# Two-block hybrid network: attention, delta rule, RWKV scan, projections and feed-forward

A Trainium2 kernel in Tile, and a series of changes to it. Each change is traced through the code, then its result is given.

The kernel runs a first block (`mixers`, `w_out1`, `ffn`) and then two layers of a second block, in which `interleave` alternates the steps of `rwkv` with those of `project_rest` and `attention`. Eight PSUM banks are allocated once; `K.bank` hands out column ranges of them in turn from a map such as `FIRST` or `SECOND`, and matmul results are evacuated by the Scalar and Vector engines. Dense products split each fp32 operand into `hi` and `lo` float32r parts, with weights loaded by sync-queue DMAs into small rings of tiles. `tri_inverse` inverts the 64-row triangular blocks that the delta rule and the RWKV scan need, starting from 16-row blocks. Tile orders conflicting accesses and grants slots per tag, while left-side and right-side pools open and close around the phases.

## The inputs

The reference program's inputs, by name, type and shape:

~~~text
x: float32 [1, 1024, 1024]
w_in: float32 [1, 1024, 3592]
conv_w: float32 [1, 4, 1536]
a_log: float32 [1, 4]
dt_bias: float32 [1, 4]
onorm_g: float32 [1, 128]
rel_bias: float32 [32, 8]
w_out: float32 [1, 1024, 1024]
g_mix_pre: float32 [1, 1024]
g_mix_post: float32 [1, 1024]
w_gate: float32 [1, 1024, 2816]
w_up: float32 [1, 1024, 2816]
w_down: float32 [1, 2816, 1024]
g_ffn_pre: float32 [1, 1024]
g_ffn_post: float32 [1, 1024]
c_2: float32 [1, 1024]
ctx_2: float32 [1, 256, 1024]
c_ctx_2: float32 [1024]
w_mod_2: float32 [2, 1024, 3072]
b_mod_2: float32 [2, 3072]
w_in_2: float32 [2, 1024, 3712]
w_out_2: float32 [2, 1024, 1024]
rwkv_conv_2: float32 [2, 3, 1280]
decay_w0_2: float32 [2, 2, 384]
decay_w2_2: float32 [2, 2, 32, 384]
iclr_a0_2: float32 [2, 2, 384]
iclr_a2_2: float32 [2, 2, 32, 384]
rwkv_k_k_2: float32 [2, 384]
rwkv_k_a_2: float32 [2, 384]
rwkv_r_k_2: float32 [2, 6, 64]
rwkv_gn_g_2: float32 [2, 384]
rwkv_gn_b_2: float32 [2, 384]
gqa_q_norm_2: float32 [2, 64]
gqa_k_norm_2: float32 [2, 64]
na_rpb_2: float32 [2, 4, 15, 31]
ln_g_2: float32 [2, 1024]
ln_b_2: float32 [2, 1024]
~~~

## The kernel

This version passes the check below. Parts that the changes do not touch are left out, as marked.

~~~python
import math
from contextlib import ExitStack
import numpy as np
import concourse.bass as bass
import concourse.tile as tile
import concourse.bacc as bacc
from concourse.bass_utils import run_bass_kernel_spmd
from concourse import mybir
F32 = mybir.dt.float32
F32R = mybir.dt.float32r
BF16 = mybir.dt.bfloat16
AF = mybir.ActivationFunctionType
ALU = mybir.AluOpType
AX = mybir.AxisListType
PSUM = bass.MemoryType.PSUM
DRAM = bass.MemoryType.DRAM
NEG = -1.0e30
FULL = [[(b, 0, 512)] for b in range(8)]
DENSE = {"mm": FULL[0] + FULL[1], "a": FULL[2] + FULL[3], "r": FULL[4] + FULL[5] + FULL[6]}
WOUT = {"mm": FULL[0] + FULL[1] + FULL[2] + FULL[3], "r": FULL[4] + FULL[5] + FULL[6]}
ATT = {"a": FULL[2], "t": FULL[3], "pv": FULL[4]}
PROJ = {**ATT, "mm": FULL[0] + FULL[1], "r": FULL[5] + FULL[6] + FULL[7]}
FIRST = {**ATT, "mm": FULL[0], "r": FULL[0], "o": FULL[1], "g": FULL[5], "h": [(6, 0, 256), (6, 256, 512)],
         "s": FULL[7]}
SECOND = {**ATT, "f": FULL[2] + FULL[3] + FULL[4], "mm": FULL[0] + FULL[1], "h": [(5, 0, 256), (6, 0, 256), (5, 256, 512), (6, 0, 256)], "z": [(6, 256, 384), (6, 384, 512)],
          "s": [(7, 0, 128), (7, 128, 256)], "py": [(7, 256, 512)]}
class Consts:
    def __init__(self):
        self.parts, self.pos, self.n = [], {}, 0
    def add(self, name, a):
        a = np.asarray(a, np.float32).reshape(128, -1)
        self.pos[name] = (self.n, a.shape[1])
        self.parts.append(a)
        self.n += a.shape[1]
    def array(self):
        return np.ascontiguousarray(np.concatenate(self.parts, axis=1))
def shape_constants():
# ... lines 38 to 43 left out
    for d in range(2):
        r, q = (j, t) if d == 0 else (t, j)
        M = (r > q) & (r // 32 == q // 32) & (r // 16 != q // 16)
        c.add(f"im{d}", -(M | (r == q)).astype(np.float32))
# ... lines 48 to 61 left out
class K:
    def __init__(self, tc, cst_ap, pos, pool, ps, dp):
        self.tc, self.nc, self.pos, self.cpool, self.ps, self.dp = tc, tc.nc, pos, pool, ps, dp
        n = cst_ap.shape[1]
        self.cst = pool.tile([128, n], F32, name="cst")
        self.nc.sync.dma_start(self.cst, cst_ap)
        self.neghalf = pool.tile([128, 1], F32, name="neghalf")
        self.nc.gpsimd.memset(self.neghalf, -0.5)
        self.ones = pool.tile([128, 64], F32, name="ones")
        self.nc.gpsimd.memset(self.ones, 1.0)
        self.zero = pool.tile([128, 1], F32, name="zero")
        self.nc.gpsimd.memset(self.zero, 0.0)
        self.flip = 0
        self.turn, self.places = {}, DENSE
        self.banks = [ps.tile([128, 512], F32, name=f"bank{i}") for i in range(8)]
    def c(self, name):
        o, n = self.pos[name]
        return self.cst[:, o:o + n]
    @property
    def ident(self):
        return self.c("ident")
    def bank(self, shape, tag):
        places = self.places[tag]
        i = self.turn.get(tag, 0)
        self.turn[tag] = i + 1
        b, c0, c1 = places[i % len(places)]
        n = math.prod(shape[1:])
        assert n <= c1 - c0, (shape, tag)
        v = self.banks[b][:shape[0], c0:c0 + n]
        if len(shape) > 2:
            names = " ".join(f"a{j}" for j in range(1, len(shape)))
            v = v.rearrange(f"p ({names}) -> p {names}", **{f"a{j}": shape[j] for j in range(1, len(shape))})
        return v
    def clear(self, tag):
        for b, c0, c1 in self.places[tag]:
            self.nc.vector.memset(self.banks[b][:, c0:c1], 0.0)
    def copy(self, out, in_, scale=None):
        self.flip ^= 1
        if self.flip:
            if scale is None:
                self.nc.scalar.copy(out, in_)
            else:
                self.nc.scalar.activation(out, in_, AF.Copy, scale=scale)
        elif scale is None:
            self.nc.vector.tensor_copy(out, in_)
        else:
            self.nc.vector.tensor_scalar(out, in_, scale, None, ALU.mult)
# ... lines 109 to 115 left out
    def flip64(self, out, in_, so, si):
# ... lines 117 to 119 left out
        else:
            nc.tensor.matmul(out[so], lhsT=in_[si], rhs=self.ident[si, si], start=True, stop=True)
    def split(self, hi, lo, raw, eng=None):
        self.nc.scalar.copy(hi, raw)
        (eng or self.nc.gpsimd).tensor_tensor(lo, raw, hi.bitcast(F32), ALU.subtract)
        return hi, lo
    def stack(self, out, raw, lo):
        self.nc.scalar.copy(out, raw)
        self.nc.gpsimd.tensor_tensor(out[lo], raw[lo], out[lo].bitcast(F32), ALU.subtract)
class Halves:
    def __init__(self, kt=8):
        self.kt, self.parts = kt, []
    def add(self, pool, name, t0, n):
        self.parts.append((t0, n, [pool.tile([128, self.kt, n], F32R, name=f"{name}{i}") for i in range(2)]))
# ... lines 134 to 137 left out
class Dense:
    def __init__(self, k, pools, rpool, width=256, raws=1):
        self.k, self.pools, self.rpool, self.width, self.raws, self.turn = k, pools, rpool, width, raws, 0
    def load(self, segs, kt=8, width=None, pool=None):
        width = width or self.width
        nc = self.k.nc
        i = "" if pool else self.turn % len(self.pools)
        if not pool:
            self.turn += 1
            pool = self.pools[i]
        hi = pool.tile([128, kt, width], F32R, tag=f"whi{i}", name="whi", bufs=1)
        lo = pool.tile([128, kt, width], F32R, tag=f"wlo{i}", name="wlo", bufs=1)
        for ap, c0 in segs:
            n = ap.shape[1]
            rw = min(128, width) if kt == 8 else width // 2
            for a in range(0, n, rw):
                m = min(rw, n - a)
                raw = self.rpool.tile([128, kt, rw], F32, tag="wraw", name="wraw", bufs=self.raws)[:, :, :m]
                nc.sync.dma_start(raw, ap[:, a:a + m].rearrange("(k p) n -> p k n", p=128))
                c = slice(c0 + a, c0 + a + m)
                self.k.split(hi[:, :, c], lo[:, :, c], raw)
        return hi, lo
    def product(self, p, lhs, rhs):
        nc = self.k.nc
        n = len(lhs)
        for kk in range(n):
# ... lines 164 to 166 left out
            nc.tensor.matmul(p, lhsT=ll, rhs=rh, start=False, stop=kk == n - 1)
    def chan(self, w, c0, hT, toks, evict, tag="mm"):
        kt = hT.kt
        for t0, n in toks:
# ... lines 171 to 173 left out
            evict(p, t0, n)
    def tok(self, w, c0, n, hT, t0, evict=None, tag="mm", p=None):
        kt = hT.kt
        if p is None:
# ... lines 178 to 180 left out
        if evict is not None:
            evict(p)
def interleave(streams):
    live = [[g, n, 0.0] for g, n in streams]
    while live:
        for s in list(live):
            s[2] += s[1]
            while s[2] >= 1.0:
                s[2] -= 1.0
                try:
                    next(s[0])
                except StopIteration:
                    live.remove(s)
                    break
def row_bc(ap, n):
    return bass.AP(tensor=ap.tensor, offset=ap.offset, ap=[[0, 128], [1, n]])
def custom(ap, off, dims):
    return bass.AP(tensor=ap.tensor, offset=ap.offset + off, ap=[list(ap.ap[0])] + [list(d) for d in dims])
def tri_inverse(k, pool, At, dirs, tag, bufs=2, keep=2, copies=2, eng=None, out=None):
    nc = k.nc
    eng = eng or nc.vector
    def new(nm, shape=(128, 4, 64), bufs=bufs):
        return pool.tile(list(shape), F32, tag=tag + nm, name=tag + nm, bufs=bufs)
    def blocks(f):
        for b in range(4):
            for h in range(2):
                f(slice(h * 64, h * 64 + 64), b)
# ... lines 208 to 213 left out
    C = new("C", (128, 4, 16))
    nc.vector.tensor_reduce(C, s4, AX.X, ALU.add)
    D = k.dp.tile([8, 16, 64], F32, tag=tag + "D", name=tag + "D", bufs=4)
    nc.sync.dma_start(D.rearrange("b j x -> (b j) x"), C.rearrange("p u t -> p (u t)"))
    R = new("R", (128, 16, 4, 16), copies)
# ... lines 219 to 224 left out
    for i in range(15):
# ... lines 226 to 231 left out
        else:
            a = custom(R, i * 64 + i + 1, [(16, 4), (1, n)])
            xi = custom(x, i, [(16, 4), (0, n)])
            o = custom(x, i + 1, [(16, 4), (1, n)])
            t = custom(tmp, 0, [(16, 4), (1, n)])
        eng.tensor_tensor(t, a, xi, ALU.mult)
        eng.tensor_tensor(o, o, t, ALU.subtract)
        if i % 5 == 4:
            yield
    U = new("U")
# ... lines 242 to 245 left out
    p = k.bank([128, 4, 64], "h")
    blocks(lambda s, b: k.flip64(p[:, b], U[:, b], s, s))
    T = new("T")
    nc.scalar.copy(T, p)
    yield
    p = k.bank([128, 4, 64], "h")
    blocks(lambda s, b: nc.tensor.matmul(p[s, b], lhsT=Bt[s, b], rhs=T[s, b], start=True, stop=True))
    X = new("X")
    for a, e, d in dirs:
        mk = k.c(f"im{d}")[:, None, :].to_broadcast([128, e - a, 64])
        nc.vector.tensor_tensor(X[:, a:e], p[:, a:e], mk, ALU.mult)
    yield
    half = [(0, 32) if d == 0 else (32, 0) for a, e, d in dirs for _ in range(a, e)]
    def quarters(f):
        for b, (s, o) in enumerate(half):
            for h in (0, 64):
                f(b, slice(h + s, h + s + 32), slice(h + o, h + o + 32), slice(s, s + 32), slice(o, o + 32))
    pu, pt = k.bank([128, 4, 64], "h"), k.bank([128, 4, 32], "h")
    blocks(lambda s, b: nc.tensor.matmul(pu[s, b], lhsT=X[s, b], rhs=U[s, b], start=True, stop=True))
    quarters(lambda b, ps, po, s, o: nc.tensor.matmul(pt[ps, b], lhsT=U[ps, b, s], rhs=X[ps, b, s], start=True, stop=True))
    T = new("T", (128, 4, 32))
    nc.vector.tensor_copy(T, pt)
    U = (out or pool).tile([128, 4, 64], F32, tag=tag + "F", name=tag + "F", bufs=keep)
    nc.scalar.copy(U, pu)
    yield
    p = k.bank([128, 4, 32], "h")
    quarters(lambda b, ps, po, s, o: nc.tensor.matmul(p[po, b], lhsT=Bt[ps, b, o], rhs=T[ps, b], start=True, stop=True))
    X = new("X", (128, 4, 32))
    nc.scalar.activation(X, p, AF.Copy, scale=-1.0)
    yield
    z = "z" in k.places
    p = k.bank([128, 4, 32], "z" if z else "h")
    quarters(lambda b, ps, po, s, o: nc.tensor.matmul(p[ps, b], lhsT=X[po, b], rhs=U[po, b, o], start=True, stop=True))
    for a, e, d in dirs:
        u = U[:, a:e, 32 - 32 * d:64 - 32 * d]
        if z:
            nc.vector.tensor_tensor(u, p[:, a:e], u, ALU.add)
            continue
        for h in (0, 64):
            r = slice(h + 32 * d, h + 32 * d + 32)
            (nc.vector.tensor_copy if h else nc.scalar.copy)(u[r], p[r, a:e])
    yield
    return U
class Stacked:
    def __init__(self, k, wk, width, bufs, raw):
        self.k, self.wk, self.width, self.bufs, self.raw = k, wk, width, bufs, raw
    def both(self, out, src):
        for i in range(2):
            self.k.nc.sync.dma_start(out[i * 64:i * 64 + 64], src)
    def keys(self, srcs, piece):
        self.kt = []
        for h, src in enumerate(srcs):
            n = src.shape[1]
            t = [self.wk.tile([128, self.width], F32R, tag=f"k{h}{i}", name=f"k{h}{i}", bufs=1)[:, :n] for i in "hl"]
# ... lines 300 to 305 left out
    def query(self, srcs):
        raw = self.wk.tile([128, 2, 128], F32, tag="qraw", name="qraw", bufs=self.bufs[0])
        for h, src in enumerate(srcs):
            self.both(raw[:, h], src)
        q = self.wk.tile([128, 2, 128], F32R, tag="qst", name="qst", bufs=self.bufs[1])
        self.k.stack(q, raw, slice(64, 128))
        return q
    def score(self, q, first=0):
        return lambda h, a, n, kt=self.kt: [(q[:, h], t[:, first + a:first + a + n]) for t in kt[h]]
def attend(k, wk, jobs, width, bufs, lag, tag="S"):
# ... lines 316 to 318 left out
    def scores():
        for segs, blocks, out in jobs:
            P = []
            total = sum(n for n, _, _ in segs)
            for h in range(2):
                while live[0] >= min(bufs, 5):
                    yield False
                live[0] += 1
                s = wk.tile([128, width], F32, tag=tag, name="S", bufs=bufs)
                mx = wk.tile([128, 7], F32, tag="mx", name="mx", bufs=6)
                c0 = np_ = 0
                for n0, score, bias in segs:
                    for a in range(0, n0, 512):
                        n = min(512, n0 - a)
                        p = k.bank([128, 512], "a")
                        ops = score(h, a, n)
                        for i, (lhsT, rhs) in enumerate(ops):
                            nc.tensor.matmul(p[:, :n], lhsT=lhsT, rhs=rhs, start=i == 0, stop=i == len(ops) - 1)
                        b = bias(h)[:, a:a + n] if bias is not None else k.zero.to_broadcast([128, n])
                        nc.vector.tensor_tensor_reduce(out=s[:, c0:c0 + n], in0=p[:, :n], in1=b, scale=1.0,
                                                       scalar=-3.0e38, op0=ALU.add, op1=ALU.max,
                                                       accum_out=mx[:, np_:np_ + 1])
                        c0 += n
# ... lines 342 to 355 left out
    def values(blocks, out, P):
# ... lines 357 to 366 left out
        for g0 in range(0, len(parts), size):
# ... lines 368 to 372 left out
            t = wk.tile([128, 4, 128], F32, tag="PT", name="PT", bufs=2)
# ... lines 374 to 403 left out
D = 1024
T = 1024
B_SLOTS = 5
def norm_T(k, wk, x_tiles, g, hT, t0, junk=None):
    nc = k.nc
    n = len(x_tiles)
    for x in x_tiles:
        j = junk() if junk else wk.tile([128, D], BF16, tag="junk", name="junk", bufs=1)
        ss = wk.tile([128, 1], F32, tag="ss", name="ss", bufs=4)
        nc.scalar.activation(j, x, AF.Square, accum_out=ss)
        rs = wk.tile([128, 1], F32, tag="rs", name="rs", bufs=4)
# ... lines 415 to 425 left out
TOKS = [(0, 512), (512, 512)]
def proj_swa(k, I, dn, wk, hT, B, pr):
    W = I["w_in"]
    for i, (c0, sc) in enumerate(((2056, 0.125), (2568, None), (3080, None))):
        w = dn.load([(W[:, c0 + pr * 128:c0 + pr * 128 + 128], 0)])
        o = wk.tile([128, T + 4], F32, tag="t", name="sqkv", bufs=B_SLOTS)[:, :T]
# ... lines 432 to 434 left out
    v = wk.tile([128, 8, 128], F32, tag="sv", name="sv", bufs=1)
# ... lines 436 to 441 left out
def proj_delta(k, I, dn, wk, hT, B):
    nc = k.nc
    W = I["w_in"]
    def slot(nm):
        return wk.tile([128, T + 4], F32, tag="t", name=nm, bufs=B_SLOTS)
# ... lines 447 to 475 left out
def proj_gate(k, I, dn, wk, hT, B):
    nc = k.nc
    W = I["w_in"]
    for i in range(4):
        w = dn.load([(W[:, 1536 + i * 128:1664 + i * 128], 0)])
        gt = wk.tile([128, T + 4], F32, tag="t", name="gt", bufs=B_SLOTS)[:, :T]
        th = wk.tile([128, T + 4], F32, tag="t", name="gth", bufs=B_SLOTS)[:, :T]
        def ev(p, t0, n):
            nc.scalar.activation(th[:, t0:t0 + n], p, AF.Tanh, scale=0.5)
            nc.vector.scalar_tensor_tensor(gt[:, t0:t0 + n], th[:, t0:t0 + n], 1.0, p, ALU.add, ALU.mult)
        dn.chan(w, 0, hT, TOKS, ev)
        nc.sync.dma_start(B.gate[:, i, :], gt)
def bias_tables(k, I, wk, B):
    nc = k.nc
    lnn = wk.tile([128, T + 4], F32, tag="t", name="lnn", bufs=B_SLOTS)[:, :T]
    nc.sync.dma_start(lnn, I["lnn"])
    for h in range(8):
        t = wk.tile([128, T], F32, tag="toep", name="toep", bufs=2)
# ... lines 494 to 496 left out
def dilated(k, I, dn, wk, we, hT, B):
    nc = k.nc
    st = Stacked(k, we, T, (1, 2), lambda n: wk.tile([128, T + 4], F32, tag="t", name="kraw", bufs=B_SLOTS)[:, :n])
    def jobs():
        for pr in range(4):
# ... lines 502 to 504 left out
            for h in range(2):
                t = wk.tile([128, T], F32, tag="toep", name="toep", bufs=2)
                nc.sync.dma_start(t, B.bias[pr * 2 + h])
                tp.append(t)
            for Q in range(8):
# ... lines 510 to 513 left out
                def out(pv, pr=pr, qs=qs):
                    yo = wk.tile([128, 128], F32, tag="yo", name="yo", bufs=2)
# ... lines 516 to 520 left out
def delta_scalars(k, I, wk, B):
    nc = k.nc
    S = B.S = {}
    sh = [128, 8, 4]
    def t32(nm):
        S[nm] = wk.tile(sh, F32, name="ds_" + nm, bufs=1)
        return S[nm]
# ... lines 528 to 534 left out
    al = wk.tile([128, 2, 4], F32, name="al", bufs=1)
    nc.sync.dma_start(al[:, 0], row_bc(I["a_log"], 4))
    nc.sync.dma_start(al[:, 1], row_bc(I["dt_bias"], 4))
    z, e, ea = t32("z"), t32("e"), wk.tile([128, 4], F32, name="ea", bufs=1)
# ... lines 539 to 558 left out
def delta_rule(k, I, wk, we, B):
    nc = k.nc
    S = B.S
    H4 = [128, 4, 128]
    state = wk.tile(H4, F32, tag="state", name="state", bufs=2)
    nc.gpsimd.memset(state, 0.0)
    def bc(ap, n):
        return ap.unsqueeze(2).to_broadcast([128, 4, n])
    def prep(b):
        P = type("P", (), {})()
        bs = slice(b * 128, b * 128 + 128)
        def t4(nm, shape=(128, 4, 128), bufs=2):
            t = (we if nm in ("src", "kb", "E", "A", "kbe") else wk).tile(list(shape), F32, tag=nm, name=nm, bufs=bufs)
            setattr(P, nm, t)
            return t
# ... lines 574 to 596 left out
        E = t4("E", (128, 4, 2, 64), 1)
# ... lines 598 to 608 left out
        A, AE = t4("A", (128, 4, 64), 1), t4("AE", (128, 4, 64))
# ... lines 610 to 630 left out
    def scan(P, b, state):
        po = k.bank(H4, "o")
        for c in range(2):
            cs = slice(c * 64, c * 64 + 64)
            pv = k.bank(H4, "s")
            for h in range(4):
                nc.tensor.matmul(pv[cs, h], lhsT=P.U[cs, h], rhs=P.vb[cs, h], start=True, stop=False)
                nc.tensor.matmul(pv[cs, h], lhsT=P.wT[:, c, h], rhs=state[:, h], start=False, stop=True)
            vn = wk.tile(H4, F32, tag="vn", name="vn", bufs=1)
            nc.scalar.copy(vn[cs], pv[cs])
            for h in range(4):
                nc.tensor.matmul(po[cs, h], lhsT=P.qd[:, h, cs], rhs=state[:, h], start=True, stop=False)
                nc.tensor.matmul(po[cs, h], lhsT=P.AE[cs, h], rhs=vn[cs, h], start=False, stop=True)
            sg = wk.tile(H4, F32, tag="sg", name="sg", bufs=1)
            e = c * 64 + 63
            nc.gpsimd.tensor_tensor(sg, state, P.Eq[:, :, e:e + 1].to_broadcast(H4), ALU.mult)
            pst = k.bank(H4, "s")
            for h in range(4):
                nc.tensor.matmul(pst[:, h], lhsT=P.kdec[cs, h], rhs=vn[cs, h], start=True, stop=True)
            state = wk.tile(H4, F32, tag="state", name="state", bufs=2)
            nc.vector.tensor_tensor(state, pst, sg, ALU.add)
            yield
        ss = wk.tile([128, 4], F32, tag="oss", name="oss", bufs=2)
        j = wk.tile(H4, F32, tag="oj", name="oj", bufs=1)
        for h in range(4):
            nc.scalar.activation(j[:, h], po[:, h], AF.Square, accum_out=ss[:, h:h + 1])
        f = wk.tile([128, 4], F32, tag="of", name="of", bufs=2)
        rq = S["rq"][:, b]
        nc.gpsimd.tensor_tensor(f, rq, rq, ALU.mult)
        nc.gpsimd.tensor_tensor(f, f, ss, ALU.mult)
        k.rsqrt(f, f, 1.0 / 128, 1e-6)
        nc.gpsimd.tensor_tensor(f, f, rq, ALU.mult)
        nc.gpsimd.tensor_scalar(f, f, 0.5, None, ALU.mult)
        nc.vector.tensor_tensor(j, po, bc(f, 128), ALU.mult)
        pt = k.bank(H4, "s")
        for h in range(4):
            nc.tensor.transpose(pt[:, h], j[:, h], k.ident)
        k.copy(j, pt, scale=B.onorm)
        nc.sync.dma_start(B.ydr[:, 0:4, b * 128:b * 128 + 128], j)
        yield
        return state
    P = yield from prep(0)
    for b in range(8):
# ... lines 674 to 687 left out
        P = P2
def mixers(k, tc, I, B):
    nc = k.nc
    with tc.tile_pool(name="b1", bufs=1, reuse_waits="tile", side="left") as wk, \
            tc.tile_pool(name="b1e", bufs=1, reuse_waits="tile", side="right") as we:
        B.convw = wk.tile([128, 12, 4], F32, name="convw")
        nc.sync.dma_start(B.convw, I["convw"])
        B.onorm = wk.tile([128, 1], F32, name="onorm")
        nc.sync.dma_start(B.onorm, I["onorm"])
        gpre = wk.tile([128, 8], F32, name="gpre")
        nc.sync.dma_start(gpre, I["g_mix_pre"])
        B.ab = wk.tile([128, 8, 8], F32, name="ab")
        B.ss = wk.tile([128, 2, 8, 4], F32, name="ssq")
# ... lines 701 to 703 left out
        def slot():
            return wk.tile([128, T + 4], F32, tag="t", name="x", bufs=B_SLOTS)[:, :T]
# ... lines 706 to 723 left out
def w_out1(k, tc, I, B, hT, gffn):
    nc = k.nc
    pool = lambda name, side: tc.tile_pool(name=name, bufs=1, reuse_waits="tile", side=side)
    with pool("w1r", "right") as wr, pool("w1a", "right") as wa, pool("w1b", "right") as wb, pool("b1o", "left") as wk:
        dn = Dense(k, [wa, wb, wb, wb], wr, raws=5)
        ws = [dn.load([(I["w_out"][:, c * 256:c * 256 + 256], 0)]) for c in range(4)]
        gpost = wk.tile([128, D], F32, name="gpost")
        nc.sync.dma_start(gpost, row_bc(I["g_mix_post"], D))
        xs = []
        for t in range(8):
            x = wk.tile([128, D], F32, tag="x", name="x", bufs=3)
# ... lines 735 to 737 left out
            for i in (1, 0):
                yr = wk.tile([128, 4, 128], F32, tag="yr", name="yr", bufs=2)
                nc.sync.dma_start(yr, B.ydr[:, i * 4:i * 4 + 4, ts_])
                if i == 0:
                    gt = wk.tile([128, 4, 128], F32, tag="gt", name="gt", bufs=2)
                    nc.sync.dma_start(gt, B.gate[:, :, ts_])
                    nc.vector.tensor_tensor(yr, yr, gt, ALU.mult)
                yh = wk.tile([128, 4, 128], F32R, tag=f"yh{i}", name="yh", bufs=2)
                yl = wk.tile([128, 4, 128], F32R, tag=f"yl{i}", name="yl", bufs=2)
# ... lines 747 to 759 left out
def post_norm(k, wk, halves, g, x, inplace=False):
    nc = k.nc
    ss = wk.tile([128, 2], F32, tag="pss", name="pss", bufs=3)
    rs = wk.tile([128, 1], F32, tag="prs", name="prs", bufs=3)
    for i, p in enumerate(halves):
        junk = wk.tile([128, 512], BF16, tag="pj", name="pj", bufs=1)
# ... lines 766 to 768 left out
    for i, p in enumerate(halves):
        c = slice(i * 512, i * 512 + 512)
        o = p if inplace else wk.tile([128, 512], F32, tag="ptmp", name="ptmp", bufs=2)
        nc.vector.scalar_tensor_tensor(o, p, rs, g[:, c], ALU.mult, ALU.mult)
        (nc.vector if inplace else nc.gpsimd).tensor_tensor(o if inplace else x[:, c], x[:, c], o, ALU.add)
def ffn(k, I, hT, dn, fp, wm, wk, side):
    nc = k.nc
    groups = [(max(a - 2, 0), a + 1) for a in range(0, 22, 3)]
    f = fp.tile([128, 8, D], F32, name="f")
    def up(m):
        w = dn.load([(I["w_gate"][:, m * 128:m * 128 + 128], 0), (I["w_up"][:, m * 128:m * 128 + 128], 128)])
        gh = wk.tile([128, T], F32R, tag="gh", name="gh", bufs=4)
        gl = wk.tile([128, T], F32R, tag="gl", name="gl", bufs=4)
        for t0, n in TOKS:
# ... lines 783 to 786 left out
            th = wm.tile([128, 512], F32, tag="fth", name="fth", bufs=2)
# ... lines 788 to 823 left out
def block1(k, tc, I, dp, M):
    nc = k.nc
    B = type("B", (), {})()
    B.spill = dp.tile([128, 12, T], F32, name="spill1")
    B.gate = dp.tile([128, 4, T], F32, name="gate1")
    B.bias = dp.tile([8, 128, T], F32, name="bias1")
    B.sqk = dp.tile([128, 4, 2, T], F32, name="sqk1")
    B.ydr = dp.tile([128, 8, T], F32, name="ydr1")
    B.x1 = dp.tile([T, D], F32, name="x1")
    mixers(k, tc, I, B)
    pool = lambda name, side: tc.tile_pool(name=name, bufs=1, reuse_waits="tile", side=side)
    weights, rest = ExitStack(), ExitStack()
    with pool("b1f", "left") as hp:
        gffn = hp.tile([128, 8], F32, name="gffn")
# ... lines 838 to 846 left out
        gpost = fp.tile([128, D], F32, name="gpost2")
# ... lines 848 to 851 left out
    def tile_(t):
        x = xp.tile([128, D], F32, tag="x2", name="x2", bufs=2)
# ... lines 854 to 857 left out
D = 1024
NT = 1280
CTX = 256
SEG = [(0, 256), (256, 512), (768, 512)]
LAT = SEG[1:]
DECAY = 0.5 * math.exp(-0.5)
ALPHA = 4 ** 0.25
def mods(k, wk, I, M):
    nc = k.nc
    cc = wk.tile([128, 2, D], F32, name="cc")
    nc.sync.dma_start(cc, bass.AP(tensor=I["cc"].tensor, offset=I["cc"].offset, ap=[[0, 128], [1, 2 * D]]))
    for v in range(2):
        for i in range(2):
            c = cc[:, v, i * 512:i * 512 + 512]
            th = wk.tile([128, 512], F32, tag="fth", name="mth", bufs=2)
# ... lines 873 to 876 left out
    for l in range(2):
        bm = wk.tile([128, 24], F32, tag="bm", name="bm", bufs=2)
        nc.sync.dma_start(bm, I["b_mod"][l])
        t = wk.tile([128, 2, 24, 2], F32, tag="mt", name="mt", bufs=2)
        for c in range(24):
            for i in range(2):
                w = wk.tile([128, 512], F32, tag="wm", name="wm", bufs=4)
                nc.sync.dma_start(w, I["w_mod"][l][c * 128:c * 128 + 128, i * 512:i * 512 + 512])
                for v in range(2):
                    j = wk.tile([128, 512], BF16, tag="mj", name="mj", bufs=1)
# ... lines 887 to 889 left out
        s = wk.tile([128, 2, 24], F32, tag="ms", name="ms", bufs=2)
        nc.vector.tensor_tensor(s, t[:, :, :, 0], t[:, :, :, 1], ALU.add)
        nc.vector.tensor_tensor(s, s, bm[:, None, :].to_broadcast([128, 2, 24]), ALU.add)
        for v in range(2):
# ... lines 894 to 897 left out
            g = wk.tile([8, 128], F32, tag="grow", name="grow", bufs=2)
# ... lines 899 to 901 left out
def heads_rsqrt_bc(k, wk, sq, t0, n, scale, mode, eps, tag="r", slow=False):
# ... lines 903 to 907 left out
    rs = wk.tile([128, 10, 2], F32, tag="hrs", name="hrs", bufs=2)[:, :nb]
# ... lines 909 to 926 left out
def project(k, I, l, last, hp, dn, hT, L):
    nc = k.nc
    W = I["w_in2"][l]
    seg_q = LAT if last else SEG
    def slot(nm):
        return hp.tile([128, 1284], F32, tag="t5", name=nm, bufs=4)
    w = None
    for j in range(10):
# ... lines 935 to 944 left out
        def ev(p, t0, n):
            o = t0 + (1 if t0 < CTX else 3)
            k.copy(raw[:, o:o + n], p)
# ... lines 948 to 958 left out
        else:
# ... lines 960 to 963 left out
            if kind == 2:
                for b0, m in ((0, 4), (4, 4), (8, 2)):
# ... lines 966 to 969 left out
                    vt = hp.tile([128, 2, 4, 64], F32, tag="vt", name="vt", bufs=2)
# ... lines 971 to 994 left out
    for t in range(10):
        p = k.bank([128, 512], "mm")[:, :384]
        dn.tok(wv, 0, 384, hT, t * 128, p=p)
        nv = hp.tile([128, 384], F32, tag="nv", name="nv", bufs=2)
        k.copy(nv, p)
        nc.sync.dma_start(L.nv[:, t], nv)
def project_rest(k, I, l, last, hp, dn, hT, L):
    nc = k.nc
    W = I["w_in2"][l]
    seg_q = LAT if last else SEG
    def slot(nm):
        return hp.tile([128, 512], F32, tag=nm, name=nm, bufs=1)
# ... lines 1007 to 1020 left out
def qk_norm(k, wk, p, t, last, L):
    nc = k.nc
    H = [128, 8, 64]
    p3 = p.rearrange("p (h d) -> p h d", d=64)
    xg = wk.tile(H, F32, tag="xg", name="xg", bufs=2)
    y = wk.tile(H, F32, tag="yr", name="yr", bufs=2)
    z = wk.tile(H, F32, tag="zr", name="zr", bufs=1)
    ss = wk.tile([128, 8], F32, tag="qss", name="qss", bufs=2)
# ... lines 1029 to 1044 left out
    for j in range(4):
        if j < 3:
            src = wk.tile([128, 2, 64], F32, tag="qsrc", name="qsrc", bufs=3)
# ... lines 1048 to 1052 left out
    o = wk.tile([128, 4, 128], F32, tag="qkT", name="qkT", bufs=2)
# ... lines 1054 to 1061 left out
def rwkv(k, wk, we, l, last, L):
# ... lines 1063 to 1065 left out
    AHEAD = 3
    NS = AHEAD + 1
    SK = [[wk.tile([128, 2, 4, 64], F32, name=f"SK{a}{h}", bufs=1) for h in range(2)] for a in range(NS)]
    HS = [slice(0, 64), slice(64, 128)]
    for a in range(NS):
        for h in range(2):
            for u in range(4):
                nc.vector.tensor_copy(SK[a][h][HS[h], 1, u], k.c("id64")[HS[h]])
    k.clear("z")
    rm = custom(k.c("rmask0"), 0, [(128, 2), (0, 2), (1, 128)])
    def t1(nm, shape, bufs=1):
        pool = we if nm in ("X", "th", "c", "ec", "enc", "kd", "bd", "be", "kap", "A") else wk
        return pool.tile(list(shape), F32, tag=nm, name=nm, bufs=bufs)
    U4 = [128, 4, 64]
    y, bt = {}, {}
    def want(s):
        return not (last and s < 2)
    def first(s):
        return s in (0, 2, 3, 4, 5)
    def group(s):
        return min(fwd[s], bwd[s])
    def prep(i):
# ... lines 1088 to 1090 left out
        P = type("P", (), {})()
# ... lines 1092 to 1095 left out
        X = P.X = t1("X", (128, 4, 2, 128), 2)
# ... lines 1097 to 1147 left out
        G = P.G = [t1(f"G{h}", (128, 4, 128), NS) for h in range(2)]
# ... lines 1149 to 1181 left out
        for h in range(2):
            nc.scalar.copy(P.sk[h][HS[1 - h], 1], pa[HS[1 - h]])
        P.bt = t1("betok", U4, NS)
        nc.scalar.copy(P.bt, pb)
        yield
        P.U = yield from tri_inverse(k, we, A, [(0, 2, 0), (2, 4, 1)], "w", bufs=AHEAD, keep=NS, copies=1,
                                     eng=nc.gpsimd, out=wk)
        return P
    def scan(P):
        s = P.s
        nxt = SK[(P.i + 1) % NS]
        py = k.bank([128, 2, 2, 64], "py") if want(s) else None
        for ci in range(2):
            us = (ci, 3 - ci)
            pw = k.bank([128, 2, 64], "s")
            for d, u in enumerate(us):
                for h in range(2):
                    nc.tensor.matmul(pw[HS[h], d], lhsT=P.G[h][:, u, 0:64], rhs=P.sk[h][:, 0, u],
                                     start=True, stop=True)
            W = t1("W", (128, 2, 64), 2)
            nc.scalar.copy(W, pw)
            yield
            pw = k.bank([128, 2, 64], "s")
            for d, u in enumerate(us):
                for h in range(2):
                    nc.tensor.matmul(pw[HS[h], d], lhsT=P.U[HS[h], u], rhs=W[HS[h], d], start=True, stop=True)
            SA = t1("SA", (128, 2, 64), 2)
            nc.scalar.activation(SA, pw, AF.Copy, scale=-1.0)
            yield
            if s < 9 or ci == 0:
                pw = k.bank([128, 2, 64], "s")
                for d, u in enumerate(us):
                    for h in range(2):
                        nc.tensor.matmul(pw[HS[h], d], lhsT=P.sk[h][:, 1, u], rhs=P.sk[h][:, 0, u],
                                         start=True, stop=False)
                        nc.tensor.matmul(pw[HS[h], d], lhsT=P.bt[HS[h], u], rhs=SA[HS[h], d],
                                         start=False, stop=True)
                for h in range(2):
                    dst = P.sk[h] if ci == 0 else nxt[h]
                    o = custom(dst[HS[h]], 64 if ci == 0 else 0, [(64 if ci == 0 else 192, 2), (1, 64)])
                    wc = custom(P.wc[HS[h]], ci, [(3 - 2 * ci, 2), (0, 64)])
                    nc.vector.tensor_tensor(o, pw[HS[h]], wc, ALU.mult)
            if want(s):
                for d, u in enumerate(us):
                    for h in range(2):
                        nc.tensor.matmul(py[HS[h], d, u % 2], lhsT=P.sk[h][:, 0, u], rhs=P.G[h][:, u, 64:128],
                                         start=True, stop=False)
                        nc.tensor.matmul(py[HS[h], d, u % 2], lhsT=SA[HS[h], d], rhs=P.AB[HS[h], u],
                                         start=False, stop=True)
            if want(s) and ci == 1:
                g = P.pr, group(s)
                pf = py.rearrange("p d c t -> p d (c t)")
                if first(s):
                    y[g] = t1(f"y{g[1]}", (128, 2, 128))
                    nc.scalar.copy(y[g], pf)
                else:
                    o = y[g][:, ::-1]
                    nc.vector.tensor_tensor(o, pf, o, ALU.add)
            yield
    def blocks(ap, g):
        return pick(ap.rearrange("p (b t) -> p b t", t=128), g, 1 if g == 0 else 11 - g)
    def end(pr, g):
# ... lines 1244 to 1297 left out
def attention(k, I, wk, l, last, L):
    nc = k.nc
    st = Stacked(k, wk, NT, (3, 3), lambda n: wk.tile([128, 640], F32, tag="kraw", name="kraw", bufs=1)[:, :n])
    def put(j, ts_):
        def out(pv):
            yo = wk.tile([128, 128], F32, tag="yo", name="yo", bufs=2)
            k.copy(yo, pv)
            nc.sync.dma_start(L.ydr[:, j, ts_], yo)
        return out
    def tiles():
        for t in ([] if last else [0, 1]) + [2, 3, 8, 9, 4, 5, 6, 7]:
            yield t, slice(t * 128, t * 128 + 128)
    def jobs():
        st.keys([L.gqk[h * 64:h * 64 + 64, 3] for h in range(2)], 640)
        v = wk.tile([128, 10, 128], F32, tag="nav", name="nav", bufs=2)
        nc.sync.dma_start(v, L.nv[:, :, 0:128])
        for j in range(3):
            for t, ts_ in tiles():
                nk = NT if t >= 2 else CTX
                q = st.query([L.gqk[h * 64:h * 64 + 64, j, ts_] for h in range(2)])
                yield ([(nk, st.score(q), None)],
                       [(b * 128, lambda h, b=b, v=v: v[:, b, h * 64:h * 64 + 64]) for b in range(nk // 128)],
                       put(3 + j, ts_))
        for p in range(2):
            v = wk.tile([128, 10, 128], F32, tag="nav", name="nav", bufs=2)
            st.keys([L.nqk[h * 64:h * 64 + 64, 2 + p] for h in range(2)], 640)
            nc.sync.dma_start(v, L.nv[:, :, 128 + p * 128:256 + p * 128])
            def val(b, rows=128):
                return lambda h, v=v: v[:rows, b, h * 64:h * 64 + 64]
            for t, ts_ in tiles():
                q = st.query([L.nqk[h * 64:h * 64 + 64, p, ts_] for h in range(2)])
                if t < 2:
                    segs, blocks = [(CTX, st.score(q), None)], [(b * 128, val(b)) for b in range(2)]
                else:
                    r0 = (t - 2) * 2
                    if r0 in (0, 2, 12, 14):
                        R0, nr = (0 if r0 < 8 else 8), 8
                        b0 = (R0 - r0 + 7) * 64
                    else:
                        R0, nr, b0 = r0 - 4, 9, 16 * 64
                    n = nr * 64
                    if t < 5 or t > 7:
                        bias = []
                        for h in range(2):
                            b = wk.tile([128, 576], F32, tag="nab", name="nab", bufs=4)
                            nc.sync.dma_start(b[:, :n], I["rpb"][l, p * 2 + h][:, b0:b0 + n])
                            bias.append(b)
                    segs = [(n, st.score(q, CTX + R0 * 64), lambda h, bias=bias: bias[h]),
                            (CTX, st.score(q), None)]
                    blocks = [(n + b * 128, val(b)) for b in range(2)]
                    blocks += [(i * 128, val(2 + R0 // 2 + i)) for i in range(4)]
                    if nr == 9:
                        blocks.append((512, val(6 + R0 // 2, 64)))
                yield segs, blocks, put(6 + p, ts_)
    yield from attend(k, wk, jobs(), NT, 5, 3)
def finish(k, tc, I, l, last, L, M, src, dst, done):
    nc = k.nc
    pool = lambda name, side: tc.tile_pool(name=f"{name}{l}", bufs=1, reuse_waits="tile", side=side)
    with pool("fr", "right") as wr, pool("fa", "right") as wa, pool("fb", "right") as wb, pool("fo", "left") as wk:
        dn = Dense(k, [wa, wb, wb, wb], wr, raws=4)
        ws = [dn.load([(I["w_out2"][l][:, c * 256:c * 256 + 256], 0)]) for c in range(4)]
        rows = wk.tile([128, 4, D], F32, name="lnrows")
        nc.sync.dma_start(rows[:, 0], row_bc(I["ln_g"][l], D))
        nc.sync.dma_start(rows[:, 1], row_bc(I["ln_b"][l], D))
        for v in range(2):
            nc.sync.dma_start(rows[:, 2 + v], M.gate[l][v:v + 1].to_broadcast([128, D]))
        for t in range(2 if last else 0, 10):
            ts_ = slice(t * 128, t * 128 + 128)
            x = wk.tile([128, D], F32, tag="lx", name="lx", bufs=4)
            nc.sync.dma_start(x, src(t))
            y = []
            for o, e in ((3, 8), (0, 3)):
                n = e - o
                yr = wk.tile([128, n, 128], F32, tag=f"yr{o}", name="yr", bufs=2)
                gt = wk.tile([128, n, 128], F32, tag=f"gt{o}", name="gt", bufs=1)
                nc.sync.dma_start(gt, L.gates[:, o:e, ts_])
                nc.sync.dma_start(yr, L.ydr[:, o:e, ts_])
                nc.vector.scalar_tensor_tensor(yr, yr, 0.5, gt, ALU.mult, ALU.mult)
                yh = wk.tile([128, n, 128], F32R, tag=f"yh{o}", name="yh", bufs=2)
                yl = wk.tile([128, n, 128], F32R, tag=f"yl{o}", name="yl", bufs=2)
                k.split(yh, yl, yr)
                y.append((o, n, yh, yl))
            st = wk.tile([128, 2, 6], F32, tag="lst", name="lst", bufs=2)
            for hf in range(2):
                p = k.bank([128, 512], "mm")
                for c in range(2):
                    w = ws[hf * 2 + c]
                    dn.product(p[:, c * 256:c * 256 + 256], [(yh[:, i], yl[:, i]) for _, n, yh, yl in y for i in range(n)],
                               [(w[0][:, o + i], w[1][:, o + i]) for o, n, _, _ in y for i in range(n)])
                c = slice(hf * 512, hf * 512 + 512)
                tmp = wk.tile([128, 512], F32, tag="ltmp", name="ltmp", bufs=2)
                nc.vector.tensor_tensor(tmp, p, rows[:, 2 + (t < 2), c], ALU.mult)
                nc.vector.scalar_tensor_tensor(x[:, c], x[:, c], ALPHA, tmp, ALU.mult, ALU.add)
                nc.vector.bn_stats(st[:, hf], x[:, c])
            mv = wk.tile([128, 4], F32, tag="lmv", name="lmv", bufs=2)
            nc.vector.bn_aggr(mv[:, 0:2], st)
            k.rsqrt(mv[:, 2:3], mv[:, 1:2], 1.0, 1e-5)
            nc.vector.scalar_tensor_tensor(mv[:, 3:4], mv[:, 0:1], -1.0, mv[:, 2:3], ALU.mult, ALU.mult)
            nc.scalar.activation(x, x, AF.Identity, scale=mv[:, 2:3], bias=mv[:, 3:4])
            nc.gpsimd.tensor_tensor(x, x, rows[:, 0], ALU.mult)
            nc.gpsimd.tensor_tensor(x, x, rows[:, 1], ALU.add)
            nc.sync.dma_start(dst(t), x)
            done(wk, t, x)
def h_tile(k, wk, M, l, xs, t, hT):
    nc = k.nc
    v = 1 if t < 2 else 0
    for kk in range(8):
        p = k.bank([128, 2, 128], "r")
        for i in range(2):
            nc.tensor.transpose(p[:, i], xs[i][:, kk * 128:kk * 128 + 128], k.ident)
        full = wk.tile([128, 256], F32, tag="hfull", name="hfull", bufs=3)
        nc.vector.tensor_scalar(full, p.rearrange("p a b -> p (a b)"), M.sc[l][:, kk, v:v + 1],
                                M.sh[l][:, kk, v:v + 1], ALU.mult, ALU.add)
        k.split(*hT.at(kk, t * 128, 256), full)
def params(k, I, l, lp, L):
    nc = k.nc
    def par(nm, shape):
        t = lp.tile(list(shape), F32, name=nm)
        nc.sync.dma_start(t, I[nm][l])
        return t
# ... lines 1418 to 1423 left out
    L.ka = lp.tile([128, 2, 3], F32, name="kah")
# ... lines 1425 to 1427 left out
def front(k, tc, I, l, last, dn, hT, L, dp):
    nc = k.nc
    for nm, shape in (("R", [128, 13, NT]), ("vT", [64, 3, 2, 20, 64]), ("nqk", [128, 4, NT]), ("gqk", [128, 4, NT]),
                      ("nv", [128, 10, 384]), ("gates", [128, 8, NT]), ("ydr", [128, 8, NT])):
        setattr(L, nm, dp.tile(shape, F32, tag=nm + "d", name=f"{nm}{l}", bufs=1))
    with tc.tile_pool(name=f"P{l}", bufs=1, reuse_waits="tile", side="left") as wk:
        L.rope = wk.tile([128, 2, 8, 64], F32, name="rope")
        nc.sync.dma_start(L.rope, I["rope"])
        qkg = wk.tile([128, 2, 64], F32, name="qkg")
        nc.sync.dma_start(qkg, bass.AP(tensor=I["qkg"].tensor, offset=I["qkg"][l].offset, ap=[[0, 128], [64, 2], [1, 64]]))
        L.qkg = wk.tile([128, 8, 64], F32, name="qkg8")
# ... lines 1439 to 1441 left out
def block2(k, tc, I, dp, M, out, dn, weights, rest, tile_):
    nc = k.nc
    xd = [dp.tile([NT, D], F32, name=f"x{l}d") for l in range(2)]
    rows = lambda ap, t: ap[t * 128:t * 128 + 128]
    pool = lambda name, side: tc.tile_pool(name=name, bufs=1, reuse_waits="tile", side=side)
# ... lines 1447 to 1452 left out
    with rest:
        for t in range(0, 10, 2):
            xs = []
            for i in (t, t + 1):
                if i < 2:
                    x = rest.pool.tile([128, D], F32, tag="x2", name="x2", bufs=2)
# ... lines 1459 to 1464 left out
    for l in range(2):
# ... lines 1466 to 1469 left out
        with pool(f"G{l}", "right") as gp, pool(f"E{l}", "right") as ep, pool(f"W{l}", "right") as rp:
            def rest_and_attention():
                with pool(f"O{l}", "left") as op:
                    for _ in project_rest(k, I, l, last, op, Dense(k, [gp], gp, width=128), hT, L):
                        for _ in range(3):
                            yield
                hps.close()
                with pool(f"A{l}", "left") as ap:
                    yield from attention(k, I, ap, l, last, L)
            interleave([(rwkv(k, rp, ep, l, last, L), 1), (rest_and_attention(), 2.5)])
        lps.close()
        k.places = WOUT
        if last:
            finish(k, tc, I, l, last, L, M, lambda t: rows(xd[1], t), lambda t: rows(out, t - 2), lambda *a: None)
            break
        y, L, hT, pend = L, type("L", (), {})(), Halves(), []
        params(k, I, 1, lps.enter_context(pool("L1", "left")), L)
        hp = hps.enter_context(pool("H1", "left"))
        for i, (t0, n) in enumerate(SEG[:2]):
            hT.add(hp, f"hB{i}", t0, n)
        def done(wk, t, x):
            pend.append(x)
            if t < 6 and t % 2:
                h_tile(k, wk, M, 1, pend[-2:], t - 1, hT)
# ... lines 1494 to 1498 left out
        with pool("hx", "right") as xp:
            for t in (6, 8):
                xs = [xp.tile([128, D], F32, tag="x2", name="x2", bufs=4) for _ in range(2)]
# ... lines 1502 to 1505 left out
CST = shape_constants()
def t5_bucket(dist):
    d = np.maximum(dist, 1).astype(np.float32)
    lb = 16 + (np.log(d / np.float32(16)) / np.float32(math.log(2048 / 16)) * np.float32(16)).astype(np.int32)
    return np.where(dist < 16, dist, np.minimum(lb, 31))
def layout(inp):
    A = {}
# ... lines 1513 to 1584 left out
def whole(tc, I, out):
    with tc.tile_pool(name="k", bufs=1, reuse_waits="tile") as kp, tc.tile_pool(name="ps", bufs=1, space=PSUM) as ps, \
            tc.tile_pool(name="dr", bufs=1, space=DRAM) as dp:
        k = K(tc, I["cst"], CST.pos, kp, ps, dp)
        M = type("M", (), {})()
        M.sc = [kp.tile([128, 8, 2], F32, name=f"sc{l}") for l in range(2)]
        M.sh = [kp.tile([128, 8, 2], F32, name=f"sh{l}") for l in range(2)]
        M.gate = [dp.tile([2, D], F32, name=f"gr{l}") for l in range(2)]
        dn, weights, rest, tile_ = block1(k, tc, I, dp, M)
        block2(k, tc, I, dp, M, out, dn, weights, rest, tile_)
def kernel(**inputs):
    nc = bacc.Bacc("TRN2", target_bir_lowering=False, num_devices=1)
    arrays, I = {}, {}
    for name, a in layout(inputs).items():
        arrays["in_" + name] = a
        I[name] = nc.dram_tensor("in_" + name, a.shape, mybir.dt.from_np(a.dtype), kind="ExternalInput").ap()
    out = nc.dram_tensor("out_x", (T, D), F32, kind="ExternalOutput").ap()
# ... lines 1602 to 1606 left out
~~~

## The check

Each version is built for the chip and then run in the instruction-level simulator with its race detector on. The run must end, and the outputs must be finite and agree with the reference within bounds. A version can fail by a data race (a PSUM bank conflict among them), a semaphore race, a deadlock, NaN or inf, wrong values, a read of memory that it has not written, or a refusal by the build. The simulator fills memory that was never written with NaN and refuses most reads of bytes that still belong to an earlier tile. Tile gives a tile its slot at its first write; tiles of one tag take their slots in the order in which the code first writes them, while other ready work may be reordered; a deadlock over slots is found when the kernel is built.

## Change 1, to the kernel above

~~~diff
--- before.py
+++ after.py
@@ -22,7 +22,7 @@
 PROJ = {**ATT, "mm": FULL[0] + FULL[1], "r": FULL[5] + FULL[6] + FULL[7]}
 FIRST = {**ATT, "mm": FULL[0], "r": FULL[0], "o": FULL[1], "g": FULL[5], "h": [(6, 0, 256), (6, 256, 512)],
          "s": FULL[7]}
-SECOND = {**ATT, "f": FULL[2] + FULL[3] + FULL[4], "mm": FULL[0] + FULL[1], "h": [(5, 0, 256), (6, 0, 256), (5, 256, 512), (6, 0, 256)], "z": [(6, 256, 384), (6, 384, 512)],
+SECOND = {**ATT, "f": FULL[2] + FULL[3] + FULL[4], "mm": FULL[0] + FULL[1], "h": [(5, 0, 256), (6, 0, 256), (5, 256, 512), (6, 256, 512)],
           "s": [(7, 0, 128), (7, 128, 256)], "py": [(7, 256, 512)]}
 class Consts:
     def __init__(self):
@@ -43,8 +43,9 @@
     c.add("id64", (j == t))
     for d in range(2):
         r, q = (j, t) if d == 0 else (t, j)
-        M = (r > q) & (r // 32 == q // 32) & (r // 16 != q // 16)
-        c.add(f"im{d}", -(M | (r == q)).astype(np.float32))
+        for m in (16, 32):
+            M = (r > q) & (r // (2 * m) == q // (2 * m)) & (r // m != q // m)
+            c.add(f"im{d}_{m}", -(M | (r == q)).astype(np.float32))
     c.add("eye16", (p % 16)[:, None] == np.arange(16)[None, :])
     c.add("blk16", (p % 64 // 16)[:, None] == np.arange(4)[None, :])
     same = (p[:, None] // 64) == (p[None, :] // 64)
@@ -196,7 +197,7 @@
     return bass.AP(tensor=ap.tensor, offset=ap.offset, ap=[[0, 128], [1, n]])
 def custom(ap, off, dims):
     return bass.AP(tensor=ap.tensor, offset=ap.offset + off, ap=[list(ap.ap[0])] + [list(d) for d in dims])
-def tri_inverse(k, pool, At, dirs, tag, bufs=2, keep=2, copies=2, eng=None, out=None):
+def tri_inverse(k, pool, At, dirs, tag, neg=False, bufs=2, keep=2, copies=2, eng=None, out=None):
     nc = k.nc
     eng = eng or nc.vector
     def new(nm, shape=(128, 4, 64), bufs=bufs):
@@ -238,7 +239,7 @@
         eng.tensor_tensor(o, o, t, ALU.subtract)
         if i % 5 == 4:
             yield
-    U = new("U")
+    U = new("U", bufs=max(bufs, 2))
     nc.gpsimd.tensor_tensor(U.rearrange("p u (q t) -> p u q t", q=4), custom(x, 0, [(16, 4), (0, 4), (1, 16)]),
                             custom(k.c("blk16"), 0, [(0, 4), (1, 4), (0, 16)]), ALU.mult)
     yield
@@ -248,43 +249,26 @@
     T = new("T")
     nc.scalar.copy(T, p)
     yield
-    p = k.bank([128, 4, 64], "h")
-    blocks(lambda s, b: nc.tensor.matmul(p[s, b], lhsT=Bt[s, b], rhs=T[s, b], start=True, stop=True))
-    X = new("X")
-    for a, e, d in dirs:
-        mk = k.c(f"im{d}")[:, None, :].to_broadcast([128, e - a, 64])
-        nc.vector.tensor_tensor(X[:, a:e], p[:, a:e], mk, ALU.mult)
-    yield
-    half = [(0, 32) if d == 0 else (32, 0) for a, e, d in dirs for _ in range(a, e)]
-    def quarters(f):
-        for b, (s, o) in enumerate(half):
-            for h in (0, 64):
-                f(b, slice(h + s, h + s + 32), slice(h + o, h + o + 32), slice(s, s + 32), slice(o, o + 32))
-    pu, pt = k.bank([128, 4, 64], "h"), k.bank([128, 4, 32], "h")
-    blocks(lambda s, b: nc.tensor.matmul(pu[s, b], lhsT=X[s, b], rhs=U[s, b], start=True, stop=True))
-    quarters(lambda b, ps, po, s, o: nc.tensor.matmul(pt[ps, b], lhsT=U[ps, b, s], rhs=X[ps, b, s], start=True, stop=True))
-    T = new("T", (128, 4, 32))
-    nc.vector.tensor_copy(T, pt)
-    U = (out or pool).tile([128, 4, 64], F32, tag=tag + "F", name=tag + "F", bufs=keep)
-    nc.scalar.copy(U, pu)
-    yield
-    p = k.bank([128, 4, 32], "h")
-    quarters(lambda b, ps, po, s, o: nc.tensor.matmul(p[po, b], lhsT=Bt[ps, b, o], rhs=T[ps, b], start=True, stop=True))
-    X = new("X", (128, 4, 32))
-    nc.scalar.activation(X, p, AF.Copy, scale=-1.0)
-    yield
-    z = "z" in k.places
-    p = k.bank([128, 4, 32], "z" if z else "h")
-    quarters(lambda b, ps, po, s, o: nc.tensor.matmul(p[ps, b], lhsT=X[po, b], rhs=U[po, b, o], start=True, stop=True))
-    for a, e, d in dirs:
-        u = U[:, a:e, 32 - 32 * d:64 - 32 * d]
-        if z:
-            nc.vector.tensor_tensor(u, p[:, a:e], u, ALU.add)
-            continue
-        for h in (0, 64):
-            r = slice(h + 32 * d, h + 32 * d + 32)
-            (nc.vector.tensor_copy if h else nc.scalar.copy)(u[r], p[r, a:e])
-    yield
+    for m in (16, 32):
+        p = k.bank([128, 4, 64], "h")
+        blocks(lambda s, b: nc.tensor.matmul(p[s, b], lhsT=Bt[s, b], rhs=T[s, b], start=True, stop=True))
+        X = new("X")
+        for a, e, d in dirs:
+            mk = k.c(f"im{d}_{m}")[:, None, :].to_broadcast([128, e - a, 64])
+            nc.vector.tensor_tensor(X[:, a:e], p[:, a:e], mk, ALU.mult)
+        yield
+        pu = k.bank([128, 4, 64], "h")
+        blocks(lambda s, b: nc.tensor.matmul(pu[s, b], lhsT=X[s, b], rhs=U[s, b], start=True, stop=True))
+        if m < 32:
+            pt = k.bank([128, 4, 64], "h")
+            blocks(lambda s, b: nc.tensor.matmul(pt[s, b], lhsT=U[s, b], rhs=X[s, b], start=True, stop=True))
+            T = new("T")
+            nc.vector.tensor_copy(T, pt)
+            U = new("U", bufs=max(bufs, 2))
+        else:
+            U = (out or pool).tile([128, 4, 64], F32, tag=tag + "F", name=tag + "F", bufs=keep)
+        nc.scalar.activation(U, pu, AF.Copy, scale=-1.0 if m == 32 and neg else 1.0)
+        yield
     return U
 class Stacked:
     def __init__(self, k, wk, width, bufs, raw):
@@ -1071,7 +1055,6 @@
         for h in range(2):
             for u in range(4):
                 nc.vector.tensor_copy(SK[a][h][HS[h], 1, u], k.c("id64")[HS[h]])
-    k.clear("z")
     rm = custom(k.c("rmask0"), 0, [(128, 2), (0, 2), (1, 128)])
     def t1(nm, shape, bufs=1):
         pool = we if nm in ("X", "th", "c", "ec", "enc", "kd", "bd", "be", "kap", "A") else wk
@@ -1184,7 +1167,7 @@
         P.bt = t1("betok", U4, NS)
         nc.scalar.copy(P.bt, pb)
         yield
-        P.U = yield from tri_inverse(k, we, A, [(0, 2, 0), (2, 4, 1)], "w", bufs=AHEAD, keep=NS, copies=1,
+        P.U = yield from tri_inverse(k, we, A, [(0, 2, 0), (2, 4, 1)], "w", neg=True, bufs=AHEAD, keep=NS, copies=1,
                                      eng=nc.gpsimd, out=wk)
         return P
     def scan(P):
@@ -1206,7 +1189,7 @@
                 for h in range(2):
                     nc.tensor.matmul(pw[HS[h], d], lhsT=P.U[HS[h], u], rhs=W[HS[h], d], start=True, stop=True)
             SA = t1("SA", (128, 2, 64), 2)
-            nc.scalar.activation(SA, pw, AF.Copy, scale=-1.0)
+            nc.scalar.copy(SA, pw)
             yield
             if s < 9 or ci == 0:
                 pw = k.bank([128, 2, 64], "s")
@@ -1476,7 +1459,7 @@
                 hps.close()
                 with pool(f"A{l}", "left") as ap:
                     yield from attention(k, I, ap, l, last, L)
-            interleave([(rwkv(k, rp, ep, l, last, L), 1), (rest_and_attention(), 2.5)])
+            interleave([(rwkv(k, rp, ep, l, last, L), 1), (rest_and_attention(), 1.6)])
         lps.close()
         k.places = WOUT
         if last:
~~~

The change replaces the 32-row tail of `tri_inverse` with a second masked 64-row step, removes the `z` places, moves the negation from `SA` into `U` through `neg`, and lowers an interleave rate. Two things are to be checked: whether the masks and `neg` give `U` the values and sign its readers need, and whether each earlier `U` keeps its slot until `pu` and `pt` have read it.

At `m = 16` the new mask tests `r // 32 == q // 32` and `r // 16 != q // 16`, which is the old `im{d}` entry for entry, so the first trip forms `X` and `pu` as before. `pu` is X^T U and `pt` is U^T X, its transpose, so the new `T` again transposes the new `U`. The `m = 32` trip repeats the step between 32-row blocks and completes the 64-row triangle. `blocks` writes all 128 partitions and 256 columns of `pu`, so nothing needs clearing. Only `m == 32 and neg` scales by -1.0. `scan` in `rwkv` reads `P.U` once, into the `pw` that `SA` now copies unnegated: one negation, as needed.

Each call writes two tiles of the `U` tag, which has `max(bufs, 2)` slots, three in `rwkv`. The `pu` and `pt` matmuls stand before the second tile's write, so the first tile's release never depends on the second, and a call has one live `U` at a time, as in the kernel. The last `U` has its own tag. `pu` and `pt` take neighbouring `h` places, which are disjoint in both maps. The rate only sets how many steps of one stream follow each step of the other, and the two streams have separate SBUF pools.

Verdict: it passes the check.

Result: the version passed the check.

## Change 2, on top of change 1

~~~diff
--- before.py
+++ after.py
@@ -93,9 +93,6 @@
             names = " ".join(f"a{j}" for j in range(1, len(shape)))
             v = v.rearrange(f"p ({names}) -> p {names}", **{f"a{j}": shape[j] for j in range(1, len(shape))})
         return v
-    def clear(self, tag):
-        for b, c0, c1 in self.places[tag]:
-            self.nc.vector.memset(self.banks[b][:, c0:c1], 0.0)
     def copy(self, out, in_, scale=None):
         self.flip ^= 1
         if self.flip:
@@ -1167,7 +1164,7 @@
         P.bt = t1("betok", U4, NS)
         nc.scalar.copy(P.bt, pb)
         yield
-        P.U = yield from tri_inverse(k, we, A, [(0, 2, 0), (2, 4, 1)], "w", neg=True, bufs=AHEAD, keep=NS, copies=1,
+        P.U = yield from tri_inverse(k, we, A, [(0, 2, 0), (2, 4, 1)], "w", bufs=AHEAD, keep=NS, copies=1,
                                      eng=nc.gpsimd, out=wk)
         return P
     def scan(P):
~~~

The change removes the method `clear` from `K` and the argument `neg=True` from the `tri_inverse` call in `rwkv`. Two things are to be checked: whether no call of `clear` remains in the kernel, and whether `P.U`, with `neg` at its default, gives `SA` the sign that the state and `py` matmuls in `scan` need.

`clear` loops over `self.places[tag]` and memsets those columns. In the version it starts from, the call `k.clear("z")` in `rwkv` is already gone and `SECOND` has no `z` entry. No other printed line calls the method, so its removal alters nothing that runs.

The last trip of `tri_inverse` writes `U` with `scale=-1.0 if m == 32 and neg else 1.0`. `neg` is now the default `False`, so `P.U` is the inverse with a plus sign. In `scan`, `pw` is P.U^T W, and `nc.scalar.copy(SA, pw)` keeps that sign. The kernel had one negation on this path, `scale=-1.0` in the write of `SA`; the path now has none.

`SA` has two readers: the `P.bt` matmul into `pw` and the `P.AB` matmul into `py`. Both run with `start=False`, so they add the correction that has to be subtracted. The first result goes through `wc` into `P.sk` and `nxt`, from which the next `W` is formed, and the second goes into `y[g]`. No printed line turns the sign back, so the reversed correction reaches the output as wrong values.

Verdict: it gives wrong values.

Result: the version gave wrong values.

~~~text
output 0 (1, 1024, 1024): relative error 3.591e-01 (under 2e-2 is asked for); farthest at (0, 50, 526): -1.0858327150344849 for 4.105842113494873
~~~

## Change 3, to the kernel above

~~~diff
--- before.py
+++ after.py
@@ -17,6 +17,7 @@
 NEG = -1.0e30
 FULL = [[(b, 0, 512)] for b in range(8)]
 DENSE = {"mm": FULL[0] + FULL[1], "a": FULL[2] + FULL[3], "r": FULL[4] + FULL[5] + FULL[6]}
+FINISH = {"mm": FULL[0] + FULL[1] + FULL[5] + FULL[7], "r": FULL[6] + FULL[2] + FULL[3]}
 WOUT = {"mm": FULL[0] + FULL[1] + FULL[2] + FULL[3], "r": FULL[4] + FULL[5] + FULL[6]}
 ATT = {"a": FULL[2], "t": FULL[3], "pv": FULL[4]}
 PROJ = {**ATT, "mm": FULL[0] + FULL[1], "r": FULL[5] + FULL[6] + FULL[7]}
@@ -1353,30 +1354,34 @@
 def finish(k, tc, I, l, last, L, M, src, dst, done):
     nc = k.nc
     pool = lambda name, side: tc.tile_pool(name=f"{name}{l}", bufs=1, reuse_waits="tile", side=side)
-    with pool("fr", "right") as wr, pool("fa", "right") as wa, pool("fb", "right") as wb, pool("fo", "left") as wk:
-        dn = Dense(k, [wa, wb, wb, wb], wr, raws=4)
+    with pool("fr", "right") as wr, pool("fa", "right") as wa, pool("fb", "right") as wb, pool("fy", "right") as wy, \
+            pool("fo", "left") as wk:
+        dn = Dense(k, [wa, wb, wb, wb], wr, raws=2)
         ws = [dn.load([(I["w_out2"][l][:, c * 256:c * 256 + 256], 0)]) for c in range(4)]
-        rows = wk.tile([128, 4, D], F32, name="lnrows")
-        nc.sync.dma_start(rows[:, 0], row_bc(I["ln_g"][l], D))
-        nc.sync.dma_start(rows[:, 1], row_bc(I["ln_b"][l], D))
+        rows = None
+        gate = wy.tile([128, 2, D], F32, name="gaterows")
         for v in range(2):
-            nc.sync.dma_start(rows[:, 2 + v], M.gate[l][v:v + 1].to_broadcast([128, D]))
+            nc.sync.dma_start(gate[:, v], M.gate[l][v:v + 1].to_broadcast([128, D]))
         for t in range(2 if last else 0, 10):
             ts_ = slice(t * 128, t * 128 + 128)
-            x = wk.tile([128, D], F32, tag="lx", name="lx", bufs=4)
-            nc.sync.dma_start(x, src(t))
             y = []
             for o, e in ((3, 8), (0, 3)):
                 n = e - o
-                yr = wk.tile([128, n, 128], F32, tag=f"yr{o}", name="yr", bufs=2)
-                gt = wk.tile([128, n, 128], F32, tag=f"gt{o}", name="gt", bufs=1)
+                yr = wy.tile([128, n, 128], F32, tag=f"yr{o}", name="yr", bufs=2)
+                gt = wy.tile([128, n, 128], F32, tag=f"gt{o}", name="gt", bufs=1)
                 nc.sync.dma_start(gt, L.gates[:, o:e, ts_])
                 nc.sync.dma_start(yr, L.ydr[:, o:e, ts_])
                 nc.vector.scalar_tensor_tensor(yr, yr, 0.5, gt, ALU.mult, ALU.mult)
-                yh = wk.tile([128, n, 128], F32R, tag=f"yh{o}", name="yh", bufs=2)
-                yl = wk.tile([128, n, 128], F32R, tag=f"yl{o}", name="yl", bufs=2)
+                yh = wy.tile([128, n, 128], F32R, tag=f"yh{o}", name="yh", bufs=2)
+                yl = wy.tile([128, n, 128], F32R, tag=f"yl{o}", name="yl", bufs=2)
                 k.split(yh, yl, yr)
                 y.append((o, n, yh, yl))
+            x = wk.tile([128, D], F32, tag="lx", name="lx", bufs=4)
+            nc.sync.dma_start(x, src(t))
+            if rows is None:
+                rows = wk.tile([128, 2, D], F32, name="lnrows")
+                nc.sync.dma_start(rows[:, 0], row_bc(I["ln_g"][l], D))
+                nc.sync.dma_start(rows[:, 1], row_bc(I["ln_b"][l], D))
             st = wk.tile([128, 2, 6], F32, tag="lst", name="lst", bufs=2)
             for hf in range(2):
                 p = k.bank([128, 512], "mm")
@@ -1386,7 +1391,7 @@
                                [(w[0][:, o + i], w[1][:, o + i]) for o, n, _, _ in y for i in range(n)])
                 c = slice(hf * 512, hf * 512 + 512)
                 tmp = wk.tile([128, 512], F32, tag="ltmp", name="ltmp", bufs=2)
-                nc.vector.tensor_tensor(tmp, p, rows[:, 2 + (t < 2), c], ALU.mult)
+                nc.vector.tensor_tensor(tmp, p, gate[:, int(t < 2), c], ALU.mult)
                 nc.vector.scalar_tensor_tensor(x[:, c], x[:, c], ALPHA, tmp, ALU.mult, ALU.add)
                 nc.vector.bn_stats(st[:, hf], x[:, c])
             mv = wk.tile([128, 4], F32, tag="lmv", name="lmv", bufs=2)
@@ -1395,7 +1400,7 @@
             nc.vector.scalar_tensor_tensor(mv[:, 3:4], mv[:, 0:1], -1.0, mv[:, 2:3], ALU.mult, ALU.mult)
             nc.scalar.activation(x, x, AF.Identity, scale=mv[:, 2:3], bias=mv[:, 3:4])
             nc.gpsimd.tensor_tensor(x, x, rows[:, 0], ALU.mult)
-            nc.gpsimd.tensor_tensor(x, x, rows[:, 1], ALU.add)
+            nc.vector.tensor_tensor(x, x, rows[:, 1], ALU.add)
             nc.sync.dma_start(dst(t), x)
             done(wk, t, x)
 def h_tile(k, wk, M, l, xs, t, hT):
@@ -1478,7 +1483,7 @@
                     yield from attention(k, I, ap, l, last, L)
             interleave([(rwkv(k, rp, ep, l, last, L), 1), (rest_and_attention(), 2.5)])
         lps.close()
-        k.places = WOUT
+        k.places = FINISH
         if last:
             finish(k, tc, I, l, last, L, M, lambda t: rows(xd[1], t), lambda t: rows(out, t - 2), lambda *a: None)
             break
~~~

The change gives `finish` its own bank map, moves the gate rows and the `yr`, `gt`, `yh` and `yl` tiles into a right-side pool `fy`, loads `x` and `rows` later, lowers `raws`, and moves one addition to `nc.vector`. Two things are to be checked: whether pool `fy` fits beside `fr`, `fa` and `fb`, and whether `gate` and `rows` supply the right loaded row at every read.

Per partition, `gate` takes 8 KiB, the `yr` and `gt` tiles 12 KiB and the `yh` and `yl` tiles 16 KiB, so `fy` needs 36 KiB. Beside it stand `fr` with two 4 KiB `wraw` tiles, `fa` with 16 KiB and `fb` with 48 KiB. All of `fy` came out of `fo`, where `rows` had four 4 KiB rows and now has two. The total over the five pools is therefore the kernel's less the two `wraw` tiles: 8 KiB smaller. Two `wraw` slots suffice, since each is free after its own `split`.

`gate[:, v]` is loaded from row `v` of `M.gate[l]` for both `v`, and the read `gate[:, int(t < 2), c]` picks the row that `2 + (t < 2)` picked. `rows` is allocated and loaded in the first trip, whether `t` starts at 0 or 2, before any read; row 0 multiplies and row 1 is added. Tile orders the DMAs before these reads, and the vector addition between the gpsimd multiply and the store of `x`. In `FINISH`, `mm` and `r` have disjoint banks with 512 columns per place.

Verdict: it passes the check.

Result: the version passed the check.

## Change 4, on top of change 3

~~~diff
--- before.py
+++ after.py
@@ -1367,8 +1367,8 @@
             y = []
             for o, e in ((3, 8), (0, 3)):
                 n = e - o
-                yr = wy.tile([128, n, 128], F32, tag=f"yr{o}", name="yr", bufs=2)
-                gt = wy.tile([128, n, 128], F32, tag=f"gt{o}", name="gt", bufs=1)
+                yr = wk.tile([128, n, 128], F32, tag=f"yr{o}", name="yr", bufs=2)
+                gt = wk.tile([128, n, 128], F32, tag=f"gt{o}", name="gt", bufs=1)
                 nc.sync.dma_start(gt, L.gates[:, o:e, ts_])
                 nc.sync.dma_start(yr, L.ydr[:, o:e, ts_])
                 nc.vector.scalar_tensor_tensor(yr, yr, 0.5, gt, ALU.mult, ALU.mult)
~~~

The change allocates the `yr` and `gt` tiles of `finish` from the left-side pool `fo` instead of the right-side pool `fy`. Two things are to be checked: whether pool `fo` with these tiles fits beside the other left-side pools open at that point, and whether the first writes of `yr` and `gt` can obtain their slots without a cycle of waits on earlier tiles.

One trip of `t` asks for `yr3` and `gt3` with 5 x 128 fp32 values and `yr0` and `gt0` with 3 x 128. With two `yr` slots and one `gt` slot per tag that is 5,120 + 2,560 + 3,072 + 1,536 bytes, or 12 KiB per partition. `fo` grows by that amount and `fy` shrinks from 36 to 24 KiB, so the sum over both sides is unchanged. `fo` still stays 24 KiB below its size in the kernel at the top, because `yh`, `yl` and two of the four rows remain in `fy`.

Each tag gets one tile per trip. A `gt` waits for the previous trip's `scalar_tensor_tensor`. A `yr` waits for the `split` two trips back, whose `yh` and `yl` slots wait for the `product` two trips before that. That `product` waits for its operands, which are written earlier, and for `mm` banks read by the earlier `tmp` multiplies. Every wait leads to an instruction earlier in the code, and none leads back to the new `yr` or `gt`. No other printed tile of `fo` uses these tags, so each first write obtains its slot.

Verdict: it passes the check.

Result: the version passed the check.
